# A change to a kernel

A Trainium2 kernel in raw Bass. Each change is traced through the code before it is run; then its result is given, and at the end why.

## The inputs

From the reference program:

~~~python
D_MODEL = 1024
BATCH = 1
SEQ = 512
DEPTH = 1
MIX_WIDTH = D_MODEL
DA_HEADS = 4
DA_QK_DIM = 64
DA_V_DIM = 2 * DA_QK_DIM
DA_WIDTH = DA_HEADS * DA_V_DIM
RET_HEADS = 4
RET_QK_DIM = 64
RET_V_DIM = 2 * RET_QK_DIM
RET_WIDTH = RET_HEADS * RET_V_DIM
Q_BLOCK = 128
RET_CHUNK = 128
EPS = 1e-6
DA_Q_COLS = DA_HEADS * 2 * DA_QK_DIM
DA_K_COLS = DA_HEADS * 2 * DA_QK_DIM
DA_V_COLS = DA_WIDTH
DA_G_COLS = DA_WIDTH
RET_Q_COLS = RET_HEADS * RET_QK_DIM
RET_K_COLS = RET_HEADS * RET_QK_DIM
RET_V_COLS = RET_WIDTH
RET_G_COLS = RET_WIDTH
IN_WIDTH = DA_Q_COLS + DA_K_COLS + DA_V_COLS + DA_G_COLS + RET_Q_COLS + RET_K_COLS + RET_V_COLS + RET_G_COLS
DEPTH_2 = 2
N_MIXERS = 2
N_MLSTM_LAYERS = (DEPTH_2 + N_MIXERS - 1) // N_MIXERS
N_ATTN_LAYERS = DEPTH_2 // N_MIXERS
MLSTM_HEADS = 4
MLSTM_QK_DIM = D_MODEL // (2 * MLSTM_HEADS)
MLSTM_V_DIM = D_MODEL // MLSTM_HEADS
MLSTM_CHUNK = 128
MLSTM_N_GATES = 4 * MLSTM_HEADS
FGATE_BIAS_LO = 3.0
FGATE_BIAS_HI = 6.0
def setup_inputs(seed=0):
    out = dict(first_inputs(seed))
    for name, value in second_inputs(seed + 1).items():
        if name != "x":
            out[name + "_2"] = value
    return out
def setup_inputs(seed=0):
    import zlib
    import numpy as np
    out = dict(_drawn_inputs(seed))
    spreads = {}
    factors = {'q_norm_w': 5.575,
     'k_norm_w': 6.895,
     'lambda_q1': 27.403,
     'lambda_k2': 3.135,
     'subln_w': 5.984,
     'norm_ffn_w_2': 3.168,
     'norm_final_w_2': 8.049,
     'mlstm_norm_w_2': 5.407,
     'attn_sink_2': 64.0,
     'attn_w_in_2': 3.0,
     'attn_w_out_2': 2.986}
    for name, (base, spread) in spreads.items():
        noise = np.random.default_rng([zlib.crc32(name.encode()), seed]).standard_normal(out[name].shape)
        drawn = base * np.exp(spread * noise) if base else spread * noise
        out[name] = __import__('jax').numpy.asarray(drawn.astype(out[name].dtype))
    for name, factor in factors.items():
        out[name] = (out[name] * factor).astype(out[name].dtype)
    return out
~~~

## The kernel

This version passes the check below. Parts that the changes do not touch are left out, as marked.

~~~python
from collections import deque
import concourse.bass as bass
from concourse import mybir
ALU = mybir.AluOpType
ACT = mybir.ActivationFunctionType
F32 = mybir.dt.float32
F32R = mybir.dt.float32r
I32 = mybir.dt.int32
AX_X = mybir.AxisListType.X
S = 512
D = 1024
KT = 8
EPS = 1e-6
NEG = -1e30
LAMBDA_INIT = 0.8 - 0.6 * 1.0
SLOPES = [2.0 ** (-8.0 * (i + 1) / 4) for i in range(4)]
NFR = 25
NFT = 12
NSC = 1400
FH = 11
MAGIC = 12582912.0
C_N1, C_MIX0, C_MIX1, C_FFN0, C_FFN1, C_FIN, C_MLN = 0, 8, 16, 24, 32, 40, 48
C_QN, C_KN, C_SUB, C_BG = 56, 57, 58, 59
C_LAM, C_DEC, C_SINK, NSMALL = 60, 316, 324, 340
K_ID, K_TF, K_TB, K_BAND, K_PERM, K_GS, K_FREQ, K_SGN, NCONST = (
    0, 128, 256, 384, 768, 896, 898, 899, 900)
def flat(after):
    out = []
    for t in after:
        if t is None:
            continue
        if isinstance(t, tuple):
            out.append(t)
        else:
            out += flat(t)
    return out
WHEN = {}
def due(toks):
    if isinstance(toks, tuple) and len(toks) == 2 and isinstance(toks[0], str):
        toks = [toks]
    return max([WHEN.get(t, 0.0) for t in flat(toks)], default=0.0)
def width(ap):
    n = 1
    for d in ap.shape[1:]:
        n *= d
    return n
class Queue:
    def __init__(self, name):
        self.name, self.items, self.n, self.seen, self.t = name, [], 0, {}, 0.0
    def add(self, fn, after, inc, us=0.1):
        self.t = max(self.t, due(after)) + us
        need = {}
        for k, v in flat(after):
            if self.seen.get(k, 0) < v:
                self.seen[k] = v
                need[k] = v
        self.items.append((list(need.items()), fn, inc))
    def op(self, fn, *after, us=0.1):
        self.n += 1
        self.add(fn, after, (self.name, 1), us)
        WHEN[self.name, self.n] = self.t + 0.07
        return (self.name, self.n)
    def quiet(self, fn, *after, us=0.1):
        self.add(fn, after, None, us)
    def play(self, eng, sems):
        for need, fn, inc in self.items:
            for k, v in need:
                eng.wait_ge(sems[k], v)
            ins = fn(eng)
            if inc:
                ins.then_inc(sems[inc[0]], inc[1])
class Free:
    def __init__(self, n):
        self.q = deque((i, []) for i in range(n))
    def take(self):
        assert self.q, "no free buffer"
        return self.q.popleft()
    def put(self, i, *toks):
        self.q.append((i, flat(toks)))
    def take_run(self, n):
        have = dict(self.q)
        at = next((i for i in sorted(have) if all(i + k in have for k in range(n))), None)
        if at is None:
            return None
        self.q = deque(x for x in self.q if not at <= x[0] < at + n)
        return at, flat(have[at + k] for k in range(n))
def weave(main, side, PE, bank, soon):
    live, need = {0: side, 1: main}, {0: None, 1: []}
    def room(n):
        return max([due(x[1]) for x in list(bank.q)[:n]])
    while live:
        can = [(due(need[i]), i) for i in live if need[i] is not None]
        can = [(max(t, room(2)) if i == 0 else t, i) for t, i in can]
        if soon:
            can.append((due(soon[0][0]), -1))
        assert can, "both streams wait"
        now = [i for t, i in can if t <= PE.t]
        n = min(now) if now else min(can)[1]
        emitted = len(WHEN)
        if n == -1:
            soon.popleft()[1]()
            got = []
        else:
            try:
                need[n] = got = next(live[n])
            except StopIteration:
                del live[n]
                got = []
        if got is not None or len(WHEN) > emitted:
            for i in live:
                if need[i] is None and (i != n or got is not None):
                    need[i] = []
    while soon:
        soon.popleft()[1]()
def blocks_kernel(nc, A, out):
    WHEN.clear()
    soon = deque()
    PE, AC, DV, PO, SP = Queue("pe"), Queue("ac"), Queue("dv"), Queue("po"), Queue("sp")
    def sb(name, shape, dt=F32):
        return nc.alloc_sbuf_tensor(name, shape, dt)
    XT = sb("XT", [128, KT, S])
    XH = sb("XH", [128, KT, S], F32R)
    XL = sb("XL", [128, KT, S], F32R)
    RB = sb("RB", [128, S])
    ACC = sb("ACC", [128, S])
    RAW = sb("RAW", [128, 2, 2048])
    WH = sb("WH", [128, 2, 2048], F32R)
    WL = sb("WL", [128, 2, 2048], F32R)
    CO = sb("CO", [128, NCONST])
    SM = sb("SM", [128, NSMALL])
    G = sb("G", [128, KT, S])
    at, _ = nc.bump_sbuf(4 * 4 * 258 * 4)
    VV = nc.alloc_sbuf_tensor_at("VV", [128, 4 * 4 * 258], F32R, offset=at)
    VF = nc.alloc_sbuf_tensor_at("VF", [128, 4 * 4 * 258], F32, offset=at)
    at, _ = nc.bump_sbuf(NFR * S * 4)
    FR = nc.alloc_sbuf_tensor_at("FR", [128, NFR, S], F32R, offset=at)
    FP = nc.alloc_sbuf_tensor_at("FP", [128, NFR, S], F32, offset=at)
    FT = sb("FT", [128, NFT, S])
    STR = sb("STR", [128, 896])
    ONE = sb("ONE", [128, 128])
    MH = sb("MH", [128, 32])
    SC = sb("SC", [128, NSC])
    PS = nc.alloc_psum_tensor("PS", [128, 8, 512], F32)
    sems = {k: nc.alloc_semaphore("s_" + k) for k in ("pe", "ac", "dv", "po", "sp")}
    def dsem(name):
        sems[name] = nc.alloc_semaphore("d_" + name)
        return name
    bank, fr, ft = Free(8), Free(NFR), Free(NFT)
    cols = [0]
    def sc(n=1):
        at = cols[0]
        cols[0] += n
        assert cols[0] <= NSC
        return SC[:, at:at + n]
    def act(o, i, f, *after, scale=1.0, bias=None, accum=None):
        us = 0.1 + 0.00083 * width(o) + (0 if accum is None else 0.19)
        if bias is None:
            return AC.op(lambda e: e.activation(o, i, f, scale=scale) if accum is None else
                         e.activation(o, i, f, scale=scale, accum_out=accum), *after, us=us)
        return AC.op(lambda e: e.activation(o, i, f, scale=scale, bias=bias) if accum is None else
                     e.activation(o, i, f, scale=scale, bias=bias, accum_out=accum), *after, us=us)
    def copy(o, i, *after, scale=1.0):
        return act(o, i, ACT.Copy, *after, scale=scale)
    def dve_us(o):
        return 0.07 + 0.00104 * width(o)
    def tt(o, a, b, op, *after, q=DV):
        us = dve_us(o) if q is DV else 0.3 + 0.165 * width(o)
        return q.op(lambda e: e.tensor_tensor(o, a, b, op), *after, us=us)
    def ts(o, a, s1, op0, *after, s2=None, op1=None, q=DV):
        if op1 is None:
            return q.op(lambda e: e.tensor_scalar(o, a, s1, None, op0), *after, us=dve_us(o))
        return q.op(lambda e: e.tensor_scalar(o, a, s1, s2, op0, op1), *after, us=dve_us(o))
    def stt(o, a, s, b, op0, op1, *after):
        return DV.op(lambda e: e.scalar_tensor_tensor(out=o, in0=a, scalar=s, in1=b, op0=op0, op1=op1), *after,
                     us=dve_us(o))
    def mm(o, l, r, start, stop, *after, last=None):
        f = lambda e: e.matmul(o, l, r, start=start, stop=stop, skip_group_check=True)
        us = 0.00042 * width(o)
        if stop if last is None else last:
            return PE.op(f, *after, us=us)
        PE.quiet(f, *after, us=us)
        return None
    def mm3(o, L, R, start, stop, *after, last=None):
        mm(o, L[0], R[0], start, False, *after, last=False)
        mm(o, L[0], R[1], False, False, last=False)
        return mm(o, L[1], R[0], False, stop, last=last)
    def mm4(o, l, r, start, stop, *after, last=None, us=None):
        f = lambda e: e.matmul(o, l, r, start=start, stop=stop, skip_group_check=True)
        us = 4 * 0.00042 * width(o) if us is None else us
        if stop if last is None else last:
            return PE.op(f, *after, us=us)
        PE.quiet(f, *after, us=us)
        return None
    def tr(o, i, ident, *after, last=True):
        f = lambda e: e.transpose(o, i, ident)
        if last:
            return PE.op(f, *after, us=0.11)
        PE.quiet(f, *after, us=0.11)
        return None
    def split(src, h, l, *after):
        th = copy(h, src, *after)
        tl = tt(l, src, h.bitcast(F32), ALU.subtract, *after, th)
        return [th, tl]
    IDN = CO[:, K_ID:K_ID + 128]
    def load(dst, src, name, *after):
        s = dsem(name)
        SP.add(lambda e: e.dma_start(dst, src), after, (s, 16), 0.1)
        WHEN[s, 16] = SP.t + 3.0
        return (s, 16)
    xv = A["xT"].rearrange("(k p) s -> p k s", p=128)
    t_sm = load(SM[:, :], A["small"], "sm")
    t_x = [load(XT[:, 2 * i:2 * i + 2, :], xv[:, 2 * i:2 * i + 2, :], f"x{i}") for i in range(1)]
    chunks = []
    B_ORDER = ("a0", "a1", "q0", "g0", "q1", "g1", "q2", "g2", "q3", "g3", "r0", "r1", "v0", "v1")
    for c in B_ORDER:
        chunks.append((A["w_in"][{"g": 0, "a": 4, "q": 6, "r": 10, "v": 12}[c[0]] + int(c[1])], 8, 256))
    for c in range(4):
        chunks.append((A["w_out"][c], 8, 256))
    chunks.append((A["m_gate"][0], 8, 128))
    M_ORDER = ("q0", "v0", "q1", "v1", "g0", "q2", "v2", "g1", "q3", "v3", "g2", "g3")
    for c in M_ORDER:
        chunks.append((A["m_in"][3 * int(c[1]) + "gvq".index(c[0])], 8, 256))
    for c in range(4):
        chunks.append((A["m_out"][c], 8, 256))
    def ffn_chunks(l):
        for half in range(2):
            for j in range(FH):
                chunks.append((A["f_in"][l * 22 + half * FH + j], 8, 256))
            for dp in range(4):
                n = (l * 2 + half) * 4 + dp
                chunks.append((A["f_oa"][n], 6, 256))
                chunks.append((A["f_ob"][n], 5, 256))
    ffn_chunks(0)
    for c in range(6):
        chunks.append((A["a_in"][c], 8, 256))
    for c in range(4):
        chunks.append((A["a_out"][c], 8, 256))
    ffn_chunks(1)
    wd = [dsem("w0"), dsem("w1")]
    w_split = [None] * len(chunks)
    w_done = [None] * len(chunks)
    w_at, w_part = [0], {}
    def w_load(j):
        ap, nk, wdt = chunks[j]
        dst = RAW[:, j % 2, 0:nk * wdt]
        after = w_split[j - 2][-1] if j >= 2 else None
        if j == 0:
            half = nk * wdt // 2
            SP.add(lambda e: e.dma_start(dst[:, 0:half], ap[:, 0:half]), [], (wd[0], 16), 1.5)
            WHEN[wd[0], 16] = SP.t + 2.0
            return
        tok = (wd[j % 2], 16 * (j // 2 + 1))
        SP.add(lambda e: e.dma_start(dst, ap), [after], (wd[j % 2], 16), 3.0)
        WHEN[tok] = SP.t + 2.0
    def w_prep(j, halves=(0, 1)):
        while w_at[0] < min(j + 2, len(chunks)):
            if w_at[0] >= 2 and w_split[w_at[0] - 2] is None:
                break
            w_load(w_at[0])
            w_at[0] += 1
        ap, nk, wdt = chunks[j]
        toks = w_part.pop(j, [])
        n0 = (nk + 1) // 2
        free = w_done[j - 2] if j >= 2 else None
        for a, b in [((0, n0), (n0, nk))[i] for i in halves]:
            r = RAW[:, j % 2, a * wdt:b * wdt]
            here = w0b if j == 0 and a else (wd[j % 2], 16 * (j // 2 + 1))
            toks.append(split(r, WH[:, j % 2, a * wdt:b * wdt], WL[:, j % 2, a * wdt:b * wdt], here, free))
        if 1 not in halves:
            w_part[j] = toks
            return
        w_split[j] = toks
        if w_at[0] == j + 2 and w_at[0] < len(chunks):
            w_load(w_at[0])
            w_at[0] += 1
    w_next = [0]
    def w_use(ahead=True):
        j = w_next[0]
        w_next[0] += 1
        for i in (j, j + 1) if ahead else (j,):
            if i < len(chunks) and w_split[i] is None:
                w_prep(i)
        ap, nk, wdt = chunks[j]
        h = WH[:, j % 2, 0:nk * wdt].rearrange("p (k n) -> p k n", n=wdt)
        l = WL[:, j % 2, 0:nk * wdt].rearrange("p (k n) -> p k n", n=wdt)
        n0 = (nk + 1) // 2
        return j, h, l, [w_split[j][0 if k < n0 else 1] for k in range(nk)]
    w_load(0)
    t_x += [load(XT[:, 2 * i:2 * i + 2, :], xv[:, 2 * i:2 * i + 2, :], f"x{i}") for i in range(1, 2)]
    w0b = load(RAW[:, 0, 1024:2048], chunks[0][0][:, 1024:2048], "w0b")
    t_x += [load(XT[:, 2 * i:2 * i + 2, :], xv[:, 2 * i:2 * i + 2, :], f"x{i}") for i in range(2, 4)]
    w_load(1)
    w_at[0] = 2
    t_co = load(CO[:, :], A["const"], "co")
    xs = [None] * KT
    st = {"x": [t_x[d // 2] for d in range(KT)], "xfree": None, "acc_read": None, "rb_read": None, "acc": None}
    def prep_tile(d, wcol):
        prep_square(d)
        if wcol != C_FIN:
            prep_parts(d, wcol)
    def prep_square(d):
        x = XT[:, d, :]
        if d == 0:
            st["acc"] = act(ACC[:, :], x, ACT.Square, st["x"][d], st["acc_read"])
        else:
            b, fb = ft.take()
            t = act(FT[:, b, :], x, ACT.Square, st["x"][d], fb)
            st["acc"] = tt(ACC[:, :], ACC[:, :], FT[:, b, :], ALU.add, t, st["acc"])
            ft.put(b, st["acc"])
    def prep_parts(d, wcol):
        w = SM[:, wcol + d:wcol + d + 1]
        x = XT[:, d, :]
        h = copy(XH[:, d, :], x, st["x"][d], t_sm, st["xfree"], scale=w)
        l = stt(XL[:, d, :], x, w, XH[:, d, :].bitcast(F32), ALU.mult, ALU.subtract, h, st["x"][d], t_sm, st["xfree"])
        xs[d] = [h, l]
    def rpow(o, i, n, *after):
        return tt(o, i, MH[:, 0:n], ALU.pow, *after, t_mh, q=PO)
    def norm_col():
        b, fb = bank.take()
        for i in range(4):
            t = mm(PS[:, b, i:i + 1], ACC[:, i * 128:(i + 1) * 128], ONE[:, 0:1], True, True,
                   st["acc"], fb, t_one, last=(i == 3))
        st["acc_read"] = t
        m, rc = sc(4), sc(4)
        t = ts(m, PS[:, b, 0:4], 1.0 / D, ALU.mult, t, s2=EPS, op1=ALU.add)
        bank.put(b, t)
        st["rc"], st["rct"] = rc, rpow(rc, m, 4, t)
    def spread(b, col, tok, fb):
        for i in range(4):
            t = tr(PS[:, b, i * 128:(i + 1) * 128], col(i), IDN, tok, fb, t_co, last=(i == 3))
        return t
    def norm_bcast():
        b, fb = bank.take()
        rc = st["rc"]
        t = spread(b, lambda i: rc[:, i:i + 1].to_broadcast([128, 128]), st["rct"], fb)
        st["rbt"] = copy(RB[:, :], PS[:, b, :], t, st["rb_read"])
        bank.put(b, st["rbt"])
    def proj_fm(h, l, wt, c0, b, fb):
        for k in range(KT):
            yield [wt[k], xs[k], fb]
            t = mm3(PS[:, b, :], (h[:, k, c0:c0 + 128], l[:, k, c0:c0 + 128]), (XH[:, k, :], XL[:, k, :]),
                    k == 0, k == KT - 1, wt[k], xs[k], fb)
        st["pt"] = t
    def proj_tm(h, l, wt, i, b, fb):
        for k in range(KT):
            if k % 2 == 0:
                yield [wt[k], xs[k], fb]
            t = mm3(PS[:, b, 0:256], (XH[:, k, i * 128:(i + 1) * 128], XL[:, k, i * 128:(i + 1) * 128]),
                    (h[:, k, 0:256], l[:, k, 0:256]), k == 0, k == KT - 1, wt[k], xs[k], fb)
        st["pt"] = t
    later, held = [], [0]
    def defer(n, fn):
        later.append([n, fn])
    def tick():
        for x in later:
            x[0] -= 1
        for x in [x for x in later if x[0] <= 0]:
            later.remove(x)
            x[1]()
    def drain():
        while later:
            tick()
    def fm_tile(h, l, wt, c0):
        b, fb = bank.take()
        yield from proj_fm(h, l, wt, c0, b, fb)
        st["pb"] = b
    t_one = DV.op(lambda e: e.memset(ONE[:, :], 1.0))
    t_mh = PO.op(lambda e: e.memset(MH[:, :], -0.5))
    def prep_all(wcol):
        w_prep(0, (0,))
        for d in range(KT):
            prep_parts(d, wcol)
            if d == 2:
                w_prep(0, (1,))
        for d in range(KT):
            prep_square(d)
    ready = {}
    def gate_tile(b, t, g, func):
        t1 = tt(G[:, g, :], PS[:, b, :], RB[:, :], ALU.mult, t, st["rbt"], st.get(("g", g)))
        bank.put(b, t1)
        st["rb_read"] = t1
        ready["g", g] = act(G[:, g, :], G[:, g, :], func, t1)
    VT = VV[:, 0:4096].rearrange("p (a i n) -> p a i n", a=2, i=4)
    def block1_proj():
        for c in B_ORDER:
            n = int(c[1])
# ... lines 387 to 393 left out
            elif c[0] == "q":
                while len(fr.q) < 4 + 2 * held[0]:
                    yield None
                j, h, l, wt = w_use()
                for u in range(2):
                    yield from fm_tile(h, l, wt, u * 128)
# ... lines 400 to 404 left out
            elif c[0] == "g":
                j, h, l, wt = w_use()
                for u in range(2):
                    yield from fm_tile(h, l, wt, u * 128)
# ... lines 409 to 430 left out
    def qk_step2(hd, u, got):
        x = qk_norm2(got, C_QN if u == 0 else C_KN)
        soon.append((x[3], lambda: qk_step3(hd, u, x)))
    def qk_step3(hd, u, x):
        ready["qkt", hd, u] = qk_norm3(x)
        held[0] -= 1
        if u == 1:
            ready["qk", hd] = [ready["qkt", hd, 0], ready["qkt", hd, 1]]
    def vproj(name, c):
        toks = []
        j, h, l, wt = w_use()
# ... lines 442 to 463 left out
        ready[name, c] = toks
    def v_evac(b, t, oh, ol, i, n, free):
        r = st["rc"][:, i:i + 1]
        t1 = copy(oh, PS[:, b, 0:n], t, st["rct"], free, scale=r)
        t2 = stt(ol, PS[:, b, 0:n], r, oh.bitcast(F32), ALU.mult, ALU.subtract, t1, t, st["rct"], free)
        bank.put(b, t1, t2)
        return [t1, t2]
    GS2 = CO[:, K_GS:K_GS + 2]
    def qk_norm1(b, t):
        f, ff = ft.take()
        q, qf = ft.take()
        t1 = copy(FT[:, f, :], PS[:, b, :], t, ff)
        t2 = act(FT[:, q, :], PS[:, b, :], ACT.Square, t, qf)
        bank.put(b, t1, t2)
        return f, t1, q, t2
    def qk_norm2(got, wcol):
        f, t1, q, t2 = got
        b, fb = bank.take()
# ... lines 482 to 487 left out
        rc = st["rc"].unsqueeze(2).to_broadcast([128, 4, 2])
# ... lines 489 to 498 left out
        f, t1, n, t, wcol = x
        b, fb = bank.take()
# ... lines 501 to 507 left out
        tk = split(FT[:, f, :], FR[:, fh, :], FR[:, fl, :], t, f1, f2)
# ... lines 509 to 536 left out
    def run(gen):
        while True:
            try:
                next(gen)
            except StopIteration as e:
                return e.value
# ... lines 543 to 550 left out
        t2 = ts(v, u, -1.0, ALU.add, t)
        yield [tl, t2]
        t2 = tt(nx, y, v, ALU.subtract, t2, tl)
        t2 = tt(y, nx, w, ALU.add, t2, tl)
        yield [t2]
        t3 = ts(ax, x, 0.0, ALU.min, t2, *after)
        return tt(o, ax, y, ALU.subtract, t2, t3)
    def strips():
        a, fa = fr.take_run(4)
        toks = []
        for i in range(4):
            f, ff = ft.take()
            src = A["dist"][:, i * 448:(i + 1) * 448]
            t = load(FT[:, f, 0:448], src, f"st{i}", ff)
            t = DV.op(lambda e, i=i, f=f: e.tensor_copy(FR[:, a + i, 0:448], FT[:, f, 0:448]), t, fa)
            ft.put(f, t)
            toks.append(t)
        ready["dist"] = (a, FR[:, a:a + 2, 0:448].bitcast(F32), FR[:, a + 2:a + 4, 0:448].bitcast(F32), toks)
    STV = STR[:, :].rearrange("p (a n) -> p a n", a=2)
    def diff_heads():
        w0, wf = fr.take_run(8)
# ... lines 572 to 575 left out
        def bias(hd):
            _, dp, dn, td = ready["dist"]
            tb = ts(STV, dp, SLOPES[hd], ALU.mult, td, st.get("bias_read"))
            return stt(STV, dn, SLOPES[hd], STV, ALU.mult, ALU.add, tb)
# ... lines 580 to 598 left out
        def exps(r):
            return [(s, sm, act(FT[:, s, :], FT[:, s, :], ACT.Exp, t1, scale=-1.0, bias=nm, accum=sm), rs)
                    for s, sm, nm, t1, rs in r]
        def weights(r):
            (s0, m0, t0, r0), (s1, m1, t1, r1) = r
            ta = DV.op(lambda e: e.reciprocal(r0, m0), t0)
            tb_ = DV.op(lambda e: e.reciprocal(r1, m1), t1)
            c1 = sc()
            tc = tt(c1, r1, ready["lam"][0], ALU.mult, tb_, ready["lam"][1])
            tc = ts(FT[:, s1, :], FT[:, s1, :], c1, ALU.mult, tc, t1)
            tw = stt(FT[:, s0, :], FT[:, s0, :], r0, FT[:, s1, :], ALU.mult, ALU.subtract, ta, t0, tc)
            ft.put(s1, tw)
            return s0, tw
        def turn(hd, qt, s0, tw):
            b, fb = bank.take()
            for kt in range(4):
                t = tr(PS[:, b, kt * 128:(kt + 1) * 128], FT[:, s0, kt * 128:(kt + 1) * 128], IDN, tw, fb, t_co, last=(kt == 3))
            ft.put(s0, t)
            tk = split(PS[:, b, :], FR[:, w0 + qt, :], FR[:, w0 + 4 + qt, :], t, wfree[0])
            wtok[hd].extend(tk)
            bank.put(b, tk)
# ... lines 620 to 634 left out
        s1, s2 = {}, {}
# ... lines 636 to 668 left out
    def head_norm(b, t, g, w):
        q, qf = ft.take()
        t2 = act(FT[:, q, :], PS[:, b, :], ACT.Square, t, qf)
        if w is not None:
            t1 = stt(G[:, g, :], PS[:, b, :], w[0], G[:, g, :], ALU.mult, ALU.mult, t, t2, w[1], ready["g", g])
        else:
            t1 = tt(G[:, g, :], PS[:, b, :], G[:, g, :], ALU.mult, t, t2, ready["g", g])
        bank.put(b, t1, t2)
        return q, t2, t1, g
    def head_col(x):
        q, t2, t1, g = x
        b, fb = bank.take()
        for i in range(4):
            t = mm(PS[:, b, i:i + 1], FT[:, q, i * 128:(i + 1) * 128], ONE[:, 0:1], True, True, t2, fb, t_one, last=(i == 3))
        ft.put(q, t)
        m, p = sc(4), sc(4)
        t = ts(m, PS[:, b, 0:4], 1.0 / 128, ALU.mult, t, s2=EPS, op1=ALU.add)
        bank.put(b, t)
        return p, rpow(p, m, 4, t), t1, g, None
    def head_spread(x):
        p, t, t1, g, _ = x
        b, fb = bank.take()
        t = spread(b, lambda i: p[:, i:i + 1].to_broadcast([128, 128]), t, fb)
        t = tt(G[:, g, :], G[:, g, :], PS[:, b, :], ALU.mult, t, t1)
        bank.put(b, t)
        ready["mix", g] = t
    def ret_heads():
# ... lines 696 to 700 left out
        _, dp, dn, td = ready["dist"]
# ... lines 702 to 761 left out
        head_spread(x)
    def out_proj(next_w):
        mt = {}
        def parts(k):
            (a, fa), (b, fb) = fr.take(), fr.take()
            tk = split(G[:, k, :], FR[:, a, :], FR[:, b, :], ready["mix", k], fa, fb)
            mt[k] = (a, b, tk)
            st["g", k] = tk
        def make():
            k = len(mt)
            ok = k < KT and ("mix", k) in ready and len(fr.q) >= 2 + st.get("fr_kept", 0)
            if ok:
                parts(k)
            return ok
        full = []
        def piece(c, cur, k, u):
            j, h, l, wt, bs, todo = cur
            b, fb = bs[u]
            ma, mb, tk = mt[k]
            t = mm3(PS[:, b, :], (h[:, k, u * 128:u * 128 + 128], l[:, k, u * 128:u * 128 + 128]),
                    (FR[:, ma, :], FR[:, mb, :]), k == 0, k == KT - 1, wt[k], tk, fb)
            if k == KT - 1:
                full.append((2 * c + u, b, t))
            return t
        def adds():
            while full:
                add_tile(*full.pop(0), next_w)
# ... lines 789 to 821 left out
        for a, b, tk in mt.values():
            fr.put(a, t)
            fr.put(b, t)
        for k in range(KT):
            ready.pop(("mix", k))
            ready.pop(("mixl", k), None)
    def add_tile(d, b, t, next_w):
        x = XT[:, d, :]
        tx = tt(x, x, PS[:, b, :], ALU.add, t, st["x"][d], xs[d])
        bank.put(b, tx)
        st["x"][d] = tx
        if next_w is not None:
            prep_tile(d, next_w)
    def ffn(l, next_w, at_mid=None):
        first = True
        for half in range(2):
            hid = []
            hf = [(fr.take(), fr.take()) for _ in range(FH)]
            for f in range(FH):
                j, h, lo, wt = w_use()
                bg, fg = bank.take()
                for _ in proj_fm(h, lo, wt, 0, bg, fg):
                    pass
                tg = st["pt"]
                if first:
                    norm_col()
                bu, fu = bank.take()
                for _ in proj_fm(h, lo, wt, 128, bu, fu):
                    pass
                tu = st["pt"]
                if first:
                    norm_bcast()
                    first = False
                w_done[j] = tu
                a, fa = ft.take()
                s, fs = ft.take()
                u, fu_ = ft.take()
                t1 = tt(FT[:, a, :], PS[:, bg, :], RB[:, :], ALU.mult, tg, st["rbt"], fa)
                t2 = act(FT[:, s, :], FT[:, a, :], ACT.Silu, t1, fs)
                t3 = tt(FT[:, u, :], PS[:, bu, :], RB[:, :], ALU.mult, tu, st["rbt"], fu_)
                st["rb_read"] = t3
                bank.put(bg, t1)
                bank.put(bu, t3)
                t4 = tt(FT[:, a, :], FT[:, s, :], FT[:, u, :], ALU.mult, t2, t3)
                ft.put(s, t4)
                ft.put(u, t4)
                (hh, f1), (hl, f2) = hf[f]
                tk = split(FT[:, a, :], FR[:, hh, :], FR[:, hl, :], t4, f1, f2)
                ft.put(a, tk)
                hid.append((hh, hl, tk))
            if half == 1:
                st["xfree"] = tu
            for dp in range(4):
                b0, b1 = bank.take(), bank.take()
                k0 = 0
                for nk in (6, 5):
                    j, h, lo, wt = w_use()
                    for u, (b, fb) in enumerate((b0, b1)):
                        for k in range(nk):
                            hh, hl, tk = hid[k0 + k]
                            t = mm3(PS[:, b, :], (h[:, k, u * 128:u * 128 + 128], lo[:, k, u * 128:u * 128 + 128]),
                                    (FR[:, hh, :], FR[:, hl, :]), k0 + k == 0, k0 + k == FH - 1, wt[k], tk, fb,
                                    last=(k == nk - 1))
                        if nk == 5:
                            add_tile(2 * dp + u, b, t, next_w if half == 1 else None)
                    w_done[j] = t
                    k0 += nk
                if half == 1 and dp == 1 and at_mid is not None:
                    at_mid()
            for hh, hl, tk in hid:
                fr.put(hh, t)
                fr.put(hl, t)
    def m_gates():
        while "mgate" not in ready:
            yield None
        b, tp = ready.pop("mgate")
        T = [ft.take() for _ in range(8)]
        F = [FT[:, x[0], :] for x in T]
        fr_ = [x[1] for x in T]
        t = tt(F[0], PS[:, b, :], RB[:, :], ALU.mult, tp, st["rbt"], fr_)
        st["rb_read"] = t
        bank.put(b, t)
        t = ts(F[0], F[0], SM[:, C_BG:C_BG + 1], ALU.add, t, t_sm)
        yield [t]
        tl = yield from log_sigmoid(F[7], F[0], F[1:7], t, fr_)
        yield [tl]
        ones = ONE[64:96, 0:1].to_broadcast([32, S])
        ones2 = ONE[96:128, 0:1].to_broadcast([32, S])
        B, Aa, M, NM, m = F[1], F[2], F[3], F[4], F[5]
        ta = DV.op(lambda e: e.tensor_tensor_scan(B[0:32, :], ones, F[7][64:96, :], 0.0, ALU.mult, ALU.add), tl, t_one, us=0.6)
        yield [ta]
        tb = DV.op(lambda e: e.tensor_tensor_scan(B[32:64, ::-1], ones2, F[7][96:128, ::-1], 0.0, ALU.mult, ALU.add), tl, t_one, us=0.6)
        yield [tb]
        t = tt(Aa[0:64, :], F[0][0:64, :], B[0:64, :], ALU.subtract, ta, tb)
        ta = DV.op(lambda e: e.tensor_tensor_scan(M[0:32, :], Aa[0:32, :], Aa[0:32, :], 0.0, ALU.max, ALU.max), t, us=0.6)
        yield [ta]
        tb = DV.op(lambda e: e.tensor_tensor_scan(M[32:64, ::-1], Aa[32:64, ::-1], Aa[32:64, ::-1], 0.0, ALU.max, ALU.max), t, us=0.6)
        yield [tb]
        t1 = ts(NM[0:64, :], M[0:64, :], -1.0, ALU.mult, ta, tb)
        t2 = tt(m[0:64, :], B[0:64, :], M[0:64, :], ALU.add, ta, tb)
        t2 = act(m[0:64, :], m[0:64, :], ACT.Exp, t2, scale=-1.0)
        acol, ecol = sc(256), sc(256)
        yield [t1, t2]
        ncol = sc(256)
        b2, f2 = bank.take()
        for i in range(4):
            c = slice(i * 128, i * 128 + 128)
            t3 = tr(PS[:, b2, i * 64:i * 64 + 64], NM[0:64, c], CO[0:64, K_ID:K_ID + 64], t1, f2, t_co, last=(i == 3))
        tc = DV.op(lambda e: e.tensor_copy(ncol, PS[:, b2, 0:256]), t3)
        bank.put(b2, tc)
        b1, f1 = bank.take()
        for i in range(4):
            c = slice(i * 128, i * 128 + 128)
            tr(PS[:, b1, i * 64:i * 64 + 64], Aa[0:64, c], CO[0:64, K_ID:K_ID + 64], t, f1, t_co, last=False)
        for i in range(4):
            c = slice(i * 128, i * 128 + 128)
            t3 = tr(PS[:, b1, 256 + i * 64:256 + i * 64 + 64], m[0:64, c], CO[0:64, K_ID:K_ID + 64], t2, last=(i == 3))
        ta = DV.op(lambda e: e.tensor_copy(acol, PS[:, b1, 0:256]), t3)
        tb = DV.op(lambda e: e.tensor_copy(ecol, PS[:, b1, 256:512]), t3)
        bank.put(b1, ta, tb)
        for i in range(8):
            ft.put(T[i][0], t, t1, t3, tl, ta)
        ready["mg"] = (acol, ecol, [ta, tb], ncol, tc)
    def m_proj():
        j, h, l, wt = w_use()
# ... lines 947 to 951 left out
        V = VF[:, :].rearrange("p (s i n) -> p s i n", s=4, i=4)
# ... lines 953 to 1005 left out
    def m_heads():
        yield from m_gates()
        acol, ecol, tcol, ncol, tnm = ready["mg"]
        V = VF[:, :].rearrange("p (s i n) -> p s i n", s=4, i=4)
        H = {}
        def rows(hd):
            nmb = []
            for d in range(2):
                b, fb = bank.take()
                n = 32 * d + hd
                t = spread(b, lambda i: ncol[:, 64 * i + n:64 * i + n + 1].to_broadcast([128, 128]), tnm, fb)
                f, ff = ft.take()
                t = copy(FT[:, f, :], PS[:, b, :], t, ff)
                bank.put(b, t)
                nmb.append((f, t))
            H[hd] = {"nmb": nmb, "gt": {}, "gtok": {}, "nmr": [[], []]}
        def part(hd, kt):
            x = H[hd]
            qh, ql, tq = ready["mqk", hd, 0]
# ... lines 1025 to 1090 left out
        def norm(hd, i, f, t, pw):
            return hd, i, f, ts(FT[:, f, 0:256], FT[:, f, 0:256], pw, ALU.mult, t)
# ... lines 1093 to 1119 left out
        yield from m_turn(*n2)
    def m_turn(hd, i, f, tok):
        while ("g", 2 * hd + 1) not in ready:
            yield None
        yield tok
        b, fb = bank.take()
# ... lines 1126 to 1136 left out
    def a_rope_tables():
        T = [ft.take() for _ in range(4)]
        ci, cs = ft.take()
        si, ss = ft.take()
        F = [FT[:, x[0], :] for x in T]
        free = [x[1] for x in T] + [cs, ss]
# ... lines 1143 to 1162 left out
        ready["rope"] = (ci, si, [ta, tb])
    def rope(b, t, scale):
        f, ff = ft.take()
        g, gf = ft.take()
        if "rope_r" not in ready:
            ci, si, tr_ = ready["rope"]
            ready["rope_r"] = st["rb_read"] = [
                tt(FT[:, x, :], FT[:, x, :], RB[:, :], ALU.mult, tr_, st["rbt"]) for x in (ci, si)]
        t1 = copy(FT[:, f, :], PS[:, b, :], t, ff, scale=scale)
        bank.put(b, t1)
        return f, g, gf, t1
    def rope2(x):
        f, g, gf, t1 = x
        ci, si, _ = ready["rope"]
        tr_ = ready["rope_r"]
        b, fb = bank.take()
        t2 = mm(PS[:, b, :], CO[:, K_PERM:K_PERM + 128], FT[:, f, :], True, True, t1, fb, t_co)
# ... lines 1180 to 1186 left out
        tk = split(FT[:, f, :], FR[:, fh, :], FR[:, fl, :], tb, f1, f2)
# ... lines 1188 to 1190 left out
    def a_proj():
        V = VF[:, 0:1024].rearrange("p (i n) -> p i n", i=4)
        nsk = sc(16)
        ready["nsk"] = (nsk, ts(nsk, SM[:, C_SINK:C_SINK + 16], -1.0, ALU.mult, t_sm))
        def finish(key, u, x):
            ready.setdefault(key + ("l",), []).append(rope2(x))
            held[0] -= 1
            if u == 1:
                ready[key] = ready[key + ("l",)]
        def roped(key, u, x):
            held[0] += 1
            soon.append((x[3], lambda: finish(key, u, x)))
        for c in range(6):
            j, h, l, wt = w_use()
            if c == 1:
                toks = []
                for i in range(4):
                    b, fb = bank.take()
                    yield from proj_tm(h, l, wt, i, b, fb)
                    t = st["pt"]
                    r = st["rc"][:, i:i + 1]
                    t1 = copy(V[:, i, :], PS[:, b, 0:256], t, st["rct"], st["vv_free"], scale=r)
                    bank.put(b, t1)
                    toks.append(t1)
                    if i % 2:
                        tick()
                w_done[j] = t
                ready["av"] = toks
                continue
            key = ("ak",) if c == 0 else ("aq", c - 2)
            while len(fr.q) < 4 + 2 * held[0]:
                yield None
            for u in range(2):
                yield from fm_tile(h, l, wt, u * 128)
                b, t = st["pb"], st["pt"]
                if c == 0 and u == 0:
                    norm_col()
                    defer(1, lambda b=b, t=t: roped(("ak",), 0, rope(b, t, 1.0)))
                    continue
                if c == 0:
                    norm_bcast()
                tick()
                x = rope(b, t, 1.0 if c == 0 else -0.125)
                roped(key, u, x)
            w_done[j] = t
        st["xfree"] = t
        drain()
        while held[0]:
            yield None
    def a_heads():
        V = VF[:, 0:1024].rearrange("p (i n) -> p i n", i=4)
# ... lines 1242 to 1245 left out
        def stage1(n):
# ... lines 1247 to 1249 left out
            W = (k1 - k0) * 128
# ... lines 1251 to 1274 left out
            return S_, W, nm, sm, es, dn, rd, t1, t2, ta
        def stage2(S_, W, nm, sm, es, dn, rd, t1, t2, ta):
            t3 = [act(FT[:, S_[g], 0:W], FT[:, S_[g], 0:W], ACT.Exp, t2, t1, scale=-1.0, bias=nm[:, g:g + 1],
                      accum=sm[:, g:g + 1]) for g in range(2)]
            t4 = act(es, es, ACT.Exp, ta)
            t = tt(dn, sm, es, ALU.add, t3, t4)
            t = DV.op(lambda e: e.reciprocal(rd, dn), t)
            return S_, W, [ts(FT[:, S_[g], 0:W], FT[:, S_[g], 0:W], rd[:, g:g + 1], ALU.mult, t, t3) for g in range(2)]
        def stage3(n, S_, W, tw):
            x0 = p0 + 4 * (n // 2 % 2) + 2 * (n % 2)
            toks = []
# ... lines 1286 to 1296 left out
        def stage4(n, ptok, W):
# ... lines 1298 to 1323 left out
            st["apv"] = t
        s1, s2, s3 = {}, {}, {}
        for n in range(len(items) + 3):
            if n < len(items):
                while ("aq", items[n][0]) not in ready or "av" not in ready:
                    yield None
                yield [y[2] for y in ready["aq", items[n][0]] + ready["ak",]]
                s1[n] = stage1(n)
            if n - 1 in s1:
                s2[n - 1] = stage2(*s1.pop(n - 1))
            if n - 3 in s3:
                yield s3[n - 3][0]
                stage4(n - 3, *s3.pop(n - 3))
            if n - 2 in s2:
                yield s2[n - 2][2]
                s3[n - 2] = stage3(n - 2, *s2.pop(n - 2))
        for i in range(8):
            fr.put(p0 + i, st["apv"])
        for x in ready["ak",]:
            fr.put(x[0], st["apv"])
            fr.put(x[1], st["apv"])
        ci, si, _ = ready["rope"]
        ft.put(ci, st["rope_read"])
        ft.put(si, st["rope_read"])
    prep_all(C_N1)
    def side1():
        while "lam" not in ready:
            yield None
        st["fr_kept"] = 8
        yield from diff_heads()
        yield from ret_heads()
    def chain(*gens):
        for g in gens:
            yield from g
    weave(chain(block1_proj(), out_proj(C_MIX0)), side1(), PE, bank, soon)
    for g in range(8):
        ready.pop(("g", g))
    cols[0] = 0
    weave(chain(m_proj(), out_proj(C_FFN0)), m_heads(), PE, bank, soon)
    cols[0] = 0
    ffn(0, C_MIX1, a_rope_tables)
    cols[0] = 0
    weave(chain(a_proj(), out_proj(C_FFN1)), a_heads(), PE, bank, soon)
    ffn(1, C_FIN)
    norm_col()
    rc = st["rc"]
    b, fb = bank.take()
    t = spread(b, lambda i: rc[:, i:i + 1].to_broadcast([128, 128]), st["rct"], fb)
    oo = out.rearrange("(k p) s -> p k s", p=128)
    so = dsem("out")
    for d in range(KT):
        f, ff = ft.take()
        t1 = stt(FT[:, f, :], XT[:, d, :], SM[:, C_FIN + d:C_FIN + d + 1], PS[:, b, :], ALU.mult, ALU.mult, t, st["x"][d], ff)
        SP.add(lambda e, d=d, f=f: e.dma_start(oo[:, d, :], FT[:, f, :]), [t1], (so, 16))
    assert w_next[0] == len(chunks)
    with nc.Block() as block:
        @block.sync
        def _(e):
            SP.play(e, sems)
            e.wait_ge(sems["out"], 16 * KT)
        @block.scalar
        def _(e):
            AC.play(e, sems)
        @block.vector
        def _(e):
            DV.play(e, sems)
        @block.gpsimd
        def _(e):
            PO.play(e, sems)
        @block.tensor
        def _(e):
            PE.play(e, sems)
def lay_out(inputs):
    import numpy as np
    f = np.float32
    a = {k: np.asarray(v) for k, v in inputs.items()}
    def pack(w, blocks):
        w = w.reshape(w.shape[0] // 128, 128, w.shape[1] // 128, 128)[:, :, blocks, :]
        k, p, n, c = w.shape
        w = w.reshape(k, p, n // 2, 2, c).transpose(2, 1, 0, 3, 4)
        return np.ascontiguousarray(w).reshape(n // 2, p, k * 256)
# ... lines 1405 to 1411 left out
    for to, of in ((0, 0), (64, 4), (32, 8), (96, 12)):
# ... lines 1413 to 1427 left out
        for half in range(2):
# ... lines 1429 to 1431 left out
    def col(w):
        return w.reshape(-1, 128).T
    def rep(w):
        return np.broadcast_to(w.reshape(1, -1), (128, w.size))
    small = np.concatenate([
        col(a["norm_w"][0]), col(a["norm_mix_w_2"][0]), col(a["norm_mix_w_2"][1]), col(a["norm_ffn_w_2"][0]),
        col(a["norm_ffn_w_2"][1]), col(a["norm_final_w_2"]), col(a["mlstm_norm_w_2"][0]),
        np.tile(a["q_norm_w"][0], 2)[:, None], np.tile(a["k_norm_w"][0], 2)[:, None], a["subln_w"][0][:, None],
# ... lines 1440 to 1452 left out
    freq = np.tile(inv, 4)[:, None]
# ... lines 1454 to 1476 left out
def kernel(**inputs):
# ... lines 1478 to 1484 left out
    for name, a in arrays.items():
        aps[name] = nc.dram_tensor("in_" + name, a.shape, _mybir.dt.from_np(a.dtype), kind="ExternalInput").ap()
    out = nc.dram_tensor("out_0", (D, S), _mybir.dt.float32, kind="ExternalOutput").ap()
# ... lines 1488 to 1491 left out
~~~

## The check

Each version is built for the chip and then run in the instruction-level simulator with its race detector on. The run must end, and the outputs must be finite and agree with the reference within bounds. A version can fail by a data race, a semaphore race, a deadlock, NaN or inf, wrong values, a read of memory that it has not written, or a refusal by the build. The simulator fills memory that was never written with NaN and refuses most reads of bytes that still belong to an earlier tile. The race detector takes semaphore waits and drains, with what follows from them, as order. Queue order serves between TensorE's matmuls and transposes, except in the row-tile case below; on another engine it does not order a compute instruction's write after an earlier compute instruction's read, whatever the distance. It also counts as data races, when nothing orders them, two engines on one PSUM bank and 32-partition quadrant, reads included; two matmuls from different row tiles of one tiling mode into one bank and quadrant; and two Pool instructions in which different Q7 cores both read or both write the same 16 partitions, the cores being counted from each operand's start partition. A wait on an engine's compute instruction covers its earlier compute instructions. Most reads of SBUF or PSUM bytes last written under another tensor's name are refused, padding included.

## Change 1, to the kernel above

~~~diff
--- before.py
+++ after.py
@@ -208,8 +208,6 @@
         WHEN[s, 16] = SP.t + 3.0
         return (s, 16)
     xv = A["xT"].rearrange("(k p) s -> p k s", p=128)
-    t_sm = load(SM[:, :], A["small"], "sm")
-    t_x = [load(XT[:, 2 * i:2 * i + 2, :], xv[:, 2 * i:2 * i + 2, :], f"x{i}") for i in range(1)]
     chunks = []
     B_ORDER = ("a0", "a1", "q0", "g0", "q1", "g1", "q2", "g2", "q3", "g3", "r0", "r1", "v0", "v1")
     for c in B_ORDER:
@@ -239,36 +237,28 @@
     wd = [dsem("w0"), dsem("w1")]
     w_split = [None] * len(chunks)
     w_done = [None] * len(chunks)
-    w_at, w_part = [0], {}
+    w_at = [0]
     def w_load(j):
         ap, nk, wdt = chunks[j]
         dst = RAW[:, j % 2, 0:nk * wdt]
         after = w_split[j - 2][-1] if j >= 2 else None
-        if j == 0:
-            half = nk * wdt // 2
-            SP.add(lambda e: e.dma_start(dst[:, 0:half], ap[:, 0:half]), [], (wd[0], 16), 1.5)
-            WHEN[wd[0], 16] = SP.t + 2.0
-            return
-        tok = (wd[j % 2], 16 * (j // 2 + 1))
+        tok = (wd[j % 2], 16 * (j // 2 + (4 if j % 2 == 0 else 1)))
         SP.add(lambda e: e.dma_start(dst, ap), [after], (wd[j % 2], 16), 3.0)
         WHEN[tok] = SP.t + 2.0
-    def w_prep(j, halves=(0, 1)):
+    def w_prep(j):
         while w_at[0] < min(j + 2, len(chunks)):
             if w_at[0] >= 2 and w_split[w_at[0] - 2] is None:
                 break
             w_load(w_at[0])
             w_at[0] += 1
         ap, nk, wdt = chunks[j]
-        toks = w_part.pop(j, [])
+        toks = []
         n0 = (nk + 1) // 2
         free = w_done[j - 2] if j >= 2 else None
-        for a, b in [((0, n0), (n0, nk))[i] for i in halves]:
+        for a, b in ((0, n0), (n0, nk)):
             r = RAW[:, j % 2, a * wdt:b * wdt]
-            here = w0b if j == 0 and a else (wd[j % 2], 16 * (j // 2 + 1))
-            toks.append(split(r, WH[:, j % 2, a * wdt:b * wdt], WL[:, j % 2, a * wdt:b * wdt], here, free))
-        if 1 not in halves:
-            w_part[j] = toks
-            return
+            toks.append(split(r, WH[:, j % 2, a * wdt:b * wdt], WL[:, j % 2, a * wdt:b * wdt],
+                              (wd[j % 2], 16 * (j // 2 + (4 if j % 2 == 0 else 1))), free))
         w_split[j] = toks
         if w_at[0] == j + 2 and w_at[0] < len(chunks):
             w_load(w_at[0])
@@ -283,12 +273,17 @@
         ap, nk, wdt = chunks[j]
         h = WH[:, j % 2, 0:nk * wdt].rearrange("p (k n) -> p k n", n=wdt)
         l = WL[:, j % 2, 0:nk * wdt].rearrange("p (k n) -> p k n", n=wdt)
-        n0 = (nk + 1) // 2
-        return j, h, l, [w_split[j][0 if k < n0 else 1] for k in range(nk)]
-    w_load(0)
-    t_x += [load(XT[:, 2 * i:2 * i + 2, :], xv[:, 2 * i:2 * i + 2, :], f"x{i}") for i in range(1, 2)]
-    w0b = load(RAW[:, 0, 1024:2048], chunks[0][0][:, 1024:2048], "w0b")
-    t_x += [load(XT[:, 2 * i:2 * i + 2, :], xv[:, 2 * i:2 * i + 2, :], f"x{i}") for i in range(2, 4)]
+        return j, h, l, [w_split[j][k * len(w_split[j]) // nk] for k in range(nk)]
+    t_x, t_w0, t_n1 = [], [], None
+    for i in range(4):
+        part = slice(512 * i, 512 * i + 512)
+        t_x.append(load(XT[:, 2 * i:2 * i + 2, :], xv[:, 2 * i:2 * i + 2, :], f"x{i}"))
+        SP.add(lambda e, part=part: e.dma_start(RAW[:, 0, part], chunks[0][0][:, part]), [], (wd[0], 16), 0.1)
+        t_w0.append((wd[0], 16 * (i + 1)))
+        WHEN[t_w0[i]] = SP.t + 3.0
+        if i == 0:
+            t_n1 = load(SM[:, 0:8], A["small"][:, 0:8], "n1")
+    t_sm = load(SM[:, 8:NSMALL], A["small"][:, 8:NSMALL], "sm")
     w_load(1)
     w_at[0] = 2
     t_co = load(CO[:, :], A["const"], "co")
@@ -310,8 +305,9 @@
     def prep_parts(d, wcol):
         w = SM[:, wcol + d:wcol + d + 1]
         x = XT[:, d, :]
-        h = copy(XH[:, d, :], x, st["x"][d], t_sm, st["xfree"], scale=w)
-        l = stt(XL[:, d, :], x, w, XH[:, d, :].bitcast(F32), ALU.mult, ALU.subtract, h, st["x"][d], t_sm, st["xfree"])
+        tw = t_n1 if wcol == C_N1 else t_sm
+        h = copy(XH[:, d, :], x, st["x"][d], tw, st["xfree"], scale=w)
+        l = stt(XL[:, d, :], x, w, XH[:, d, :].bitcast(F32), ALU.mult, ALU.subtract, h, st["x"][d], tw, st["xfree"])
         xs[d] = [h, l]
     def rpow(o, i, n, *after):
         return tt(o, i, MH[:, 0:n], ALU.pow, *after, t_mh, q=PO)
@@ -366,12 +362,18 @@
         st["pb"] = b
     t_one = DV.op(lambda e: e.memset(ONE[:, :], 1.0))
     t_mh = PO.op(lambda e: e.memset(MH[:, :], -0.5))
+    def warm_up():
+        b, fb = bank.take()
+        for i in range(16):
+            t = mm(PS[:, b, 0:128], ONE[:, :], ONE[:, :], True, True, t_one, fb, last=(i == 15))
+        bank.put(b, t)
     def prep_all(wcol):
-        w_prep(0, (0,))
-        for d in range(KT):
-            prep_parts(d, wcol)
-            if d == 2:
-                w_prep(0, (1,))
+        w_split[0] = []
+        for i in range(4):
+            part = slice(512 * i, 512 * i + 512)
+            w_split[0].append(split(RAW[:, 0, part], WH[:, 0, part], WL[:, 0, part], t_w0[i]))
+            prep_parts(2 * i, wcol)
+            prep_parts(2 * i + 1, wcol)
         for d in range(KT):
             prep_square(d)
     ready = {}
@@ -871,7 +873,7 @@
                 hid.append((hh, hl, tk))
             if half == 1:
                 st["xfree"] = tu
-            for dp in range(4):
+            for dp in range(3 if half == 1 and next_w == C_FIN else 4):
                 b0, b1 = bank.take(), bank.take()
                 k0 = 0
                 for nk in (6, 5):
@@ -888,9 +890,53 @@
                     k0 += nk
                 if half == 1 and dp == 1 and at_mid is not None:
                     at_mid()
+            if half == 1 and next_w == C_FIN:
+                last_pair(hid)
+                return
             for hh, hl, tk in hid:
                 fr.put(hh, t)
                 fr.put(hl, t)
+    def last_pair(hid):
+        YT, oo = G, out.rearrange("(k p) s -> p k s", p=128)
+        cw = lambda d: SM[:, C_FIN + d:C_FIN + d + 1]
+        tm = [copy(YT[:, d, :], XT[:, d, :], st["x"][d], t_sm, st["g", d], scale=cw(d)) for d in range(6)]
+        ws = [w_use(), w_use()]
+        bs = [bank.take(), bank.take()]
+        bn = [bank.take() for _ in range(2)]
+        sq = [ft.take() for _ in range(2)]
+        so = dsem("out")
+        for th in range(2):
+            c = slice(256 * th, 256 * th + 256)
+            done = []
+            for u, (b, fb) in enumerate(bs):
+                for k in range(FH):
+                    j, h, lo, wt = ws[k // 6]
+                    hh, hl, tk = hid[k]
+                    t = mm3(PS[:, b, c], (h[:, k % 6, u * 128:u * 128 + 128], lo[:, k % 6, u * 128:u * 128 + 128]),
+                            (FR[:, hh, c], FR[:, hl, c]), k == 0, k == FH - 1, wt[k % 6], tk, fb, last=(k == FH - 1))
+                done.append(t)
+            (b, fb), rc, m = bn[th], sc(2), sc(2)
+            cols2 = [slice(c.start + 128 * i, c.start + 128 * i + 128) for i in range(2)]
+            for i in range(2):
+                mm(PS[:, b, i:i + 1], ACC[:, cols2[i]], ONE[:, 0:1], True, False, st["acc"], fb, t_one, last=False)
+            for u in range(2):
+                d = 6 + u
+                x = XT[:, d, c]
+                tx = tt(x, x, PS[:, bs[u][0], c], ALU.add, done[u], st["x"][d], xs[d])
+                q, qf = sq[u]
+                t2 = act(FT[:, q, c], x, ACT.Square, tx, qf)
+                tm.append(copy(YT[:, d, c], x, tx, t_sm, st["g", d], scale=cw(d)))
+                for i in range(2):
+                    t = mm(PS[:, b, i:i + 1], FT[:, q, cols2[i]], ONE[:, 0:1], False, u == 1, t2, last=(u == 1 and i == 1))
+            t = ts(m, PS[:, b, 0:2], 1.0 / D, ALU.mult, t, s2=EPS, op1=ALU.add)
+            t = rpow(rc, m, 2, t)
+            for i in range(2):
+                t2 = tr(PS[:, b, 128 + 128 * i:256 + 128 * i], rc[:, i:i + 1].to_broadcast([128, 128]), IDN, t, t_co, last=(i == 1))
+            r = PS[:, b, 128:384].unsqueeze(1).to_broadcast([128, 4, 256])
+            for p in range(2):
+                y = YT[:, 4 * p:4 * p + 4, c]
+                t3 = tt(y, y, r, ALU.mult, t2, tm)
+                SP.add(lambda e, y=y, p=p, c=c: e.dma_start(oo[:, 4 * p:4 * p + 4, c], y), [t3], (so, 16))
     def m_gates():
         while "mgate" not in ready:
             yield None
@@ -1345,6 +1391,7 @@
         ci, si, _ = ready["rope"]
         ft.put(ci, st["rope_read"])
         ft.put(si, st["rope_read"])
+    warm_up()
     prep_all(C_N1)
     def side1():
         while "lam" not in ready:
@@ -1365,22 +1412,12 @@
     cols[0] = 0
     weave(chain(a_proj(), out_proj(C_FFN1)), a_heads(), PE, bank, soon)
     ffn(1, C_FIN)
-    norm_col()
-    rc = st["rc"]
-    b, fb = bank.take()
-    t = spread(b, lambda i: rc[:, i:i + 1].to_broadcast([128, 128]), st["rct"], fb)
-    oo = out.rearrange("(k p) s -> p k s", p=128)
-    so = dsem("out")
-    for d in range(KT):
-        f, ff = ft.take()
-        t1 = stt(FT[:, f, :], XT[:, d, :], SM[:, C_FIN + d:C_FIN + d + 1], PS[:, b, :], ALU.mult, ALU.mult, t, st["x"][d], ff)
-        SP.add(lambda e, d=d, f=f: e.dma_start(oo[:, d, :], FT[:, f, :]), [t1], (so, 16))
     assert w_next[0] == len(chunks)
     with nc.Block() as block:
         @block.sync
         def _(e):
             SP.play(e, sems)
-            e.wait_ge(sems["out"], 16 * KT)
+            e.wait_ge(sems["out"], 16 * 4)
         @block.scalar
         def _(e):
             AC.play(e, sems)
~~~

### Trace

**Step 1. Hunks in the diff's order.**
- The early `t_sm` and `x0` loads are removed; both are issued later.
- `w_load` and `w_prep` lose the half-chunk path. Even chunks now wait for `16 * (j // 2 + 4)` on `wd[0]`, odd ones for `16 * (j // 2 + 1)` on `wd[1]`.
- `w_use` maps k to a split with `k * len(w_split[j]) // nk`.
- A new load loop issues four XT loads and four quarter loads of chunk 0 into `RAW[:, 0, part]`, all four on `wd[0]`. SM is loaded in two pieces, `n1` and `sm`.
- `prep_parts` picks `t_n1` or `t_sm`.
- `warm_up` adds 16 matmuls of ONE into one PSUM bank; `prep_all` splits quarters.
- `ffn` stops at three pairs for the last half; `last_pair` does the rest, using G as YT, banks `bs` and `bn`, two FT buffers and semaphore `out`.
- The old tail is removed; the final wait drops from 16*8 to 16*4.

**Step 2. Counts on `wd`.** Chunk 0 contributes 4 × 16 = 64 to `wd[0]`. Chunk 2 then waits for 16*(1+4) = 80, and chunk 4 for 96. `w_load(0)` and `w_prep(0)` are no longer called: `prep_all` sets `w_split[0]` and `w_at[0] = 2`. Chunk 1 waits for 16 on `wd[1]`, chunk 3 for 32. The load of chunk 2 waits on `w_split[0][-1]`, the last quarter's AC and DV tokens, and a wait on an engine's compute instruction covers its earlier compute instructions, so RAW slot 0 is free. The totals agree.

**Step 3. Do the intermediate waits on `wd[0]` name one DMA each?** The loop issues
`SP.add(lambda e, part=part: e.dma_start(RAW[:, 0, part], ...), [], (wd[0], 16), 0.1)`
with an empty wait list. By hand:
- i=0: x0, then quarter 0 (columns 0:512), token (w0,16), then `n1`.
- i=1: x1, quarter 1 (512:1024), token (w0,32).
- i=2: x2, quarter 2, token (w0,48).
- i=3: x3, quarter 3, token (w0,64).

The `load` calls in between also have empty waits, so SP issues all of them without stopping. The four quarter DMAs are in flight together.

The reader is `split(RAW[:, 0, part], WH..., WL..., t_w0[i])`. At i=0 the AC copy waits for `w0 >= 16` and reads columns 0:512. Each quarter adds 16, so 16 can be reached by quarter 1, or by a mixture of engine completions from several quarters, with quarter 0 still landing. At i=1 the wait for 32 can be met by any two quarters, and at i=2 the wait for 48 by any three. Only 64 is unambiguous.

Does a shared queue order them? The Trainium skill's DMA page says two DMAs through one queue are not ordered in completion, and that two in flight on one semaphore let a wait pass before the earlier one has landed; it asks for one semaphore per in-flight slot. Nothing printed places a wait between the four.

The former code gave the second half of chunk 0 its own semaphore, `w0b`, and every later load on `wd[j % 2]` waits for the previous split on that slot. The ambiguity is therefore new. It is a wait that different increments can meet.

**Step 4. SM pieces.** `SM[:, 0:8]` is loaded under `n1`, and C_N1 is 0 with eight columns, so the first `prep_parts` reads exactly 0:8. All other columns start at 8 and come under `sm`, 8:340. Each piece has its own semaphore. Closed by `tw = t_n1 if wcol == C_N1 else t_sm`.

**Step 5. Split index.** Chunk 0 has four splits over nk=8, so k*4//8 = k//2, and each quarter holds 512/256 = 2 values of k. With two splits, nk=6 gives 0,0,0,1,1,1; nk=5 gives 0,0,0,1,1; nk=8 gives four and four. These match `n0 = (nk + 1) // 2`.

**Step 6. `warm_up`.** It reads ONE after `t_one`, and the bank goes back with t. The next taker gets t as its `fb`. No other engine touches the bank in between.

**Step 7. `last_pair`, accumulation in `bn`.** Before the squares:
`mm(PS[:, b, i:i + 1], ACC[:, cols2[i]], ONE[:, 0:1], True, False, ...)` for i = 0, 1.
Both have start true and write columns 0 and 1 of one bank, on all 128 partitions. Does the second start disturb the first group? The PSUM page says a starting matmul clears the written bits of its whole 2 KiB bank on the quadrants it writes, data left alone. After i=1, column 1 has its bit set and column 0 has it clear.

Next, u=0, i=0 runs with start False on column 0: the bit is clear, so it overwrites the ACC sum with tile 6's squares alone. u=1 then adds tile 7. Column 1 accumulates all eight tiles, column 0 only two. For th=0, tokens 0:128 get a mean square from two of eight tiles; for th=1, tokens 256:384 likewise. Their norm factor is too large, about twofold where the tiles have similar energy. That is a second fault, finite values, certain on every schedule. `skip_group_check=True` leaves it to run.

**Step 8. `last_pair`, banks between engines.** With th=1 PE writes columns 256:512 of the `bs` banks that DV read for th=0. That write carries only the old `fb`, yet PE earlier waits in order on `t2` of each u, and t2 follows `tx`, the DV read of that bank. The order holds. `bn[0]` is read by DV in `t3` while PE works on `bs` and `bn[1]`, which are other banks. The transposes into 128:384 wait for `rpow`, which follows the DV read of 0:2.

**Step 9. YT and output.** The copies into G wait on `st["g", d]`, the split tokens that last read G. `tx` waits on `xs[d]`, whose AC token covers the earlier Square read of XT. `y` multiplies SBUF by a PSUM broadcast, with one PSUM input, which is legal. Two halves times two p give four DMAs, 64 = `16 * 4`, waited for only in full. `ws` takes the two remaining chunks, so `w_next` ends at len(chunks). The parts of out_proj that are left out are not needed beyond `st["g", k] = tk`, which is printed.

**Step 10. Weighing.** Two faults stand. Step 7 gives wrong values, but only at the end of the run and only when outputs are compared. Step 3 is met at the first weight split, at the very start: waits on `wd[0]` for three counts that unordered DMA increments can satisfy, which is visible to a race detector whatever order the simulator happens to take. The partial-count waits may also be seen as a data race on RAW, though the cause is the shared semaphore. The forecast is a failure reported as a semaphore race, with wrong values behind it.

Verdict before the run: it fails with a semaphore race (chance of passing: 3 in 100).

### Result

The version failed with a semaphore race.

~~~text
SemaphoreRace: Activation (I-442) waits for semaphore $105 d_w0 >= 16, which can be met by SP (I-57) (incremented it to 16) and also by SP (I-64) (incremented it to 64): on hardware the wait may pass after either.
~~~

## Trying a fix

Step 3 found this race: Activation I-442 waits for `d_w0 >= 16`, which SP I-57 or I-64 can meet. Each quarter needs its own semaphore; `wd[0]` then starts at chunk 2. Step 7's second start in `bn` is mended too.

~~~diff
--- before.py
+++ after.py
@@ -243,5 +243,5 @@
         dst = RAW[:, j % 2, 0:nk * wdt]
         after = w_split[j - 2][-1] if j >= 2 else None
-        tok = (wd[j % 2], 16 * (j // 2 + (4 if j % 2 == 0 else 1)))
+        tok = (wd[j % 2], 16 * ((j + 1) // 2))
         SP.add(lambda e: e.dma_start(dst, ap), [after], (wd[j % 2], 16), 3.0)
         WHEN[tok] = SP.t + 2.0
@@ -259,5 +259,5 @@
             r = RAW[:, j % 2, a * wdt:b * wdt]
             toks.append(split(r, WH[:, j % 2, a * wdt:b * wdt], WL[:, j % 2, a * wdt:b * wdt],
-                              (wd[j % 2], 16 * (j // 2 + (4 if j % 2 == 0 else 1))), free))
+                              (wd[j % 2], 16 * ((j + 1) // 2)), free))
         w_split[j] = toks
         if w_at[0] == j + 2 and w_at[0] < len(chunks):
@@ -279,7 +279,5 @@
         part = slice(512 * i, 512 * i + 512)
         t_x.append(load(XT[:, 2 * i:2 * i + 2, :], xv[:, 2 * i:2 * i + 2, :], f"x{i}"))
-        SP.add(lambda e, part=part: e.dma_start(RAW[:, 0, part], chunks[0][0][:, part]), [], (wd[0], 16), 0.1)
-        t_w0.append((wd[0], 16 * (i + 1)))
-        WHEN[t_w0[i]] = SP.t + 3.0
+        t_w0.append(load(RAW[:, 0, part], chunks[0][0][:, part], f"w0q{i}"))
         if i == 0:
             t_n1 = load(SM[:, 0:8], A["small"][:, 0:8], "n1")
@@ -919,5 +917,5 @@
             cols2 = [slice(c.start + 128 * i, c.start + 128 * i + 128) for i in range(2)]
             for i in range(2):
-                mm(PS[:, b, i:i + 1], ACC[:, cols2[i]], ONE[:, 0:1], True, False, st["acc"], fb, t_one, last=False)
+                mm(PS[:, b, i:i + 1], ACC[:, cols2[i]], ONE[:, 0:1], i == 0, False, st["acc"], fb, t_one, last=False)
             for u in range(2):
                 d = 6 + u
~~~

Each quarter wait now has one possible producer. Chunks 1 and 2 wait for 16, chunks 3 and 4 for 32, and each later load follows the split that waited for its predecessor. With one start among the summing matmuls of each `bn` bank, both columns keep their ACC sums. Four more semaphores should fit. The remaining risk is a left-out reader of SM that relied on the old early `t_sm` wait, since the first preparation now waits only for `t_n1`. Chance of passing: 85 in 100.

The patched version passed the check.

The run confirms that the patched version passes the check; it was not run on a chip. The patch cures both faults: each quarter has its own semaphore, and `i == 0` leaves one start among the summing matmuls of each `bn` bank. The quarters still load without waits between them; the price is four more semaphores. The start hunk was not run alone, so its need is argued, not proven. The forecast's left-out SM reader was a guess; the run met no such fault.

## Why change 1 failed

The deciding rule is in the Trainium skill's DMA page: DMAs in flight on one semaphore that are waited for separately need one semaphore per slot, since a later one's increments can fill the count before the earlier has landed. A chip would be harmed: the split could read columns 0:512 of RAW before they arrive. In the earlier kernel `wd[0]` carried only half of chunk 0, the other half had `w0b`, and chunk 2's load waited for the split.

The trace in hindsight. The forecast was right. Step 3 decided it, and it holds: four quarter DMAs with empty wait lists on `wd[0]`, and partial counts that more than one of them can fill.

Step 2 has a slip: the line `w_at[0] = 2` stands after `w_load(1)`, not in `prep_all`, which changes nothing in the count.

Step 7's second fault holds by the PSUM page's rule: the second start clears column 0's bit. The patched version starts with `i == 0`, so column 1 finds its bit clear and overwrites. The wrong values themselves were never seen, as the race was reported first and both faults were mended in one try.

To carry over. When one load is cut into several DMAs issued without waits between them, check that each piece waited for separately has its own semaphore; on a shared one only the full total tells which bytes have landed.
